# A change to a kernel

A Trainium2 kernel in raw Bass. Each change is traced through the code before it is run; then its result is given, and at the end why.

## The inputs

From the reference program:

~~~python
D_MODEL = 1024
BATCH = 1
SEQ = 256
DEPTH = 1
MEM_LEN = 256
EPS = 1e-6
D_FF = 2816
FFN_RES_WEIGHT = 0.5
CONV_A_WIDTH = D_MODEL
CONV_A_K = 3
SSM_D_INNER = 2 * D_MODEL
SSM_HEAD_DIM = 64
SSM_HEADS = SSM_D_INNER // SSM_HEAD_DIM
SSM_GROUPS = 4
SSM_STATE = 128
SSM_CONV_K = 4
SSM_CHUNK = 128
SSM_CONV_CH = SSM_D_INNER + 2 * SSM_GROUPS * SSM_STATE
XATTN_HEADS = 4
XATTN_HEAD_DIM = D_MODEL // XATTN_HEADS
XATTN_SCALE = 1.0 / math.sqrt(XATTN_HEAD_DIM)
IN_SIZES = (CONV_A_WIDTH, CONV_A_WIDTH, CONV_A_WIDTH,
            SSM_D_INNER, SSM_CONV_CH, SSM_HEADS,
            D_MODEL, D_MODEL)
D_IN_PROJ = sum(IN_SIZES)
IN_SPLITS = tuple(int(v) for v in np.cumsum(IN_SIZES)[:-1])
DEPTH_2 = 2
N_A_LAYERS = DEPTH_2 // 2
N_B_LAYERS = DEPTH_2 - N_A_LAYERS
GDN_HEADS = 6
GDN_DK = 128
GDN_DV = 128
GDN_QK_W = GDN_HEADS * GDN_DK
GDN_V_W = GDN_HEADS * GDN_DV
CONV_K = 4
CHUNK = 64
SWA_HEADS = 12
SWA_KV_HEADS = 2
SWA_DH = 64
SWA_GROUP = SWA_HEADS // SWA_KV_HEADS
def setup_inputs(seed=0):
    out = dict(first_inputs(seed))
    for name, value in second_inputs(seed + 1).items():
        if name != "x":
            out[name + "_2"] = value
    return out
def setup_inputs(seed=0):
    import zlib
    import numpy as np
    out = dict(_drawn_inputs(seed))
    spreads = {}
    factors = {'ffn1_norm': 3.738,
     'ssm_conv_b': 3.065,
     'ssm_d': 6.445,
     'ssm_norm': 4.315,
     'xattn_norm': 8.0,
     'mem_norm': 8.0,
     'ffn2_norm': 6.115,
     'ln_mix_2': 3.074,
     'ln_ffn_2': 2.882,
     'ln_mem_2': 8.0,
     'gdn_norm_2': 5.333,
     'swa_sinks_2': 43.401,
     'ln_kv_2': 8.0}
    for name, (base, spread) in spreads.items():
        noise = np.random.default_rng([zlib.crc32(name.encode()), seed]).standard_normal(out[name].shape)
        drawn = base * np.exp(spread * noise) if base else spread * noise
        out[name] = jnp.asarray(drawn.astype(out[name].dtype))
    for name, factor in factors.items():
        out[name] = (out[name] * factor).astype(out[name].dtype)
    return out
~~~

## The kernel

This version passes the check below. Parts that the changes do not touch are left out, as marked.

~~~python
from contextlib import ExitStack
import numpy as np
import concourse.bass as bass
from concourse import mybir
F32 = mybir.dt.float32
F32R = mybir.dt.float32r
I32 = mybir.dt.int32
ALU = mybir.AluOpType
ACT = mybir.ActivationFunctionType
AX = mybir.AxisListType
P = 128
S = 256
D = 1024
# ... lines 14 to 16 left out
EPS = 1e-6
# ... lines 18 to 46 left out
PIECES, P0, G0, A0 = [], {}, {}, {}
_g = _a = 0
for _name, _n, _kind in ORDER:
    P0[_name], G0[_name], A0[_name] = len(PIECES), _g, _a
# ... lines 51 to 59 left out
NPIECE = len(PIECES)
assert NPIECE == 2 * NCHUNK
RAW, HI = 10, 6
# ... lines 63 to 78 left out
GS = 12
LEVELS = [2, 4, 8, 16, 32, 64]
# ... lines 81 to 85 left out
U0 = {}
_u = 0
for _name, _n in SMALL:
    U0[_name] = _u
# ... lines 90 to 107 left out
STAT = {"ffn0": 0}
for _i, _name in enumerate(NORM):
    STAT[_name] = _i + 1
# ... lines 111 to 118 left out
def build(nc, x_in, mem_in, mem2_in, pos_in, w_in, par_in, ident_in, ones_in, tri_in, lvl_in, rope_in,
          band_in, out):
    ctx = ExitStack()
    with ctx:
        at = [(nc.sbuf_base + 31) // 32 * 32]
        names = [0]
        def place(name, shape, dt, kb):
            names[0] += 1
            return nc.alloc_sbuf_tensor_at(f"{name}_{names[0]}", shape, dt, offset=at[0] + int(kb * 1024))
        raw = place("raw", [P, RAW, 1024], F32, 0)
        w_lo = place("w_lo", [P, RAW, 1024], F32R, 0)
        w_hi = place("w_hi", [P, HI, 1024], F32R, 40)
# ... lines 131 to 133 left out
        HB = 88
        h_hi = place("h_hi", [P, FT, S], F32R, HB)
        h_lo = place("h_lo", [P, FT, S], F32R, HB + 22)
        WB = HB + 44
        CB = WB + 68
# ... lines 139 to 164 left out
        y_a = place("y_a", [P, 2, D], F32, WB + 40)
        xbc = place("xbc", [P, 24, S], F32, WB)
        z = place("z", [P, 2, 2048], F32, WB + 24)
        sgb = place("sgb", [P, 2, D], F32, WB + 48)
# ... lines 169 to 176 left out
        v_n = place("v_n", [P, 2, D], F32, WB + 56)
# ... lines 178 to 188 left out
        lt = place("lt", [P, 6, 384], F32, WB + 38)
# ... lines 190 to 192 left out
        grow = [place("grow", [P, S], F32, HB + i) for i in range(7)]
        lrow = place("lrow", [P, S], F32, HB + 8)
        brow = place("brow", [P, S], F32, HB + 9)
# ... lines 196 to 201 stand in the diff
        iE = [place("iE", [P, GS, P], F32, HB + 18 + 6 * i) for i in range(2)]
        gdec = place("gdec", [P, 6, 384], F32, HB + 24)
        lvl = place("lvl", [P, 7, P], F32, HB + 33)
# ... lines 205 to 233 left out
        raw_landed = [sem(f"raw_landed{i}") for i in range(RAW)]
        hi_made, split_done, piece_done, row_free = sem("hi_made"), sem("split_done"), sem("piece_done"), sem("row_free")
        unit_done, unit_free = sem("unit_done"), sem("unit_free")
        s0_done, acc_part, x_up, x_turned, x_in_done = sem("s0_done"), sem("acc_part"), sem("x_up"), sem("x_turned"), sem("x_in_done")
        n_sq, n_sd, n_rs, n_xn, n_t, n_hi, n_lo = [sem(f"norm_{s}") for s in ("sq", "sd", "rs", "xn", "t", "hi", "lo")]
# ... lines 239 to 245 stand in the diff
                  "go_sum", "go_root", "go_rs", "go_hi", "rope_tab", "rope_sin", "rope_t", "gain_diag", "out_made",
                  "out_done"):
            sem(s)
        W = sems
        def bank_of(u):
            return bank[5 + u % 3]
        def done(stage, n=None):
            return P0[stage] + 2 * (NUM[stage] if n is None else n)
# ... lines 254 to 257 left out
        def stat_of(name, what):
            o = 6 * (STAT[name] % 2) + 2 * ("sum", "root", "rstd").index(what)
            return stats[:, o:o + 2]
        def turn_banks(name):
            if name in ("xattn", "ffn1", "ffn2", "ffn3", "mix_a", "out"):
                return [4, 5, 6, 7]
            g = G0[{"mix": "gate_a", "kv": "kv_v"}[name]]
            return [(g + 2) % 4, (g + 3) % 4, 4, 5]
        def proj_bank(name, s, p):
            if name == "wo1":
                return bank[(G0["mq1"] + s + p * (3 - 2 * s)) % 4]
            return bank[4 + 2 * s + p] if name == "mix" else bank[[FB[0], FB[2], FB[1], TB][2 * s + p]]
# ... lines 270 to 295 left out
        def run(steps):
            for _ in steps:
# ... lines 298 to 308 left out
        block = ctx.enter_context(nc.Block())
        @block.sync
        def _(sp):
            for q, (c, h) in enumerate(PIECES):
                if q == 2:
                    sp.wait_ge(W["loaded_x0"], 16)
                if q >= RAW:
                    sp.wait_ge(piece_done, q - RAW + 1)
                sp.dma_start(raw[:, q % RAW, :], w_in[c][:, 1024 * h:1024 * h + 1024]).then_inc(raw_landed[q % RAW], 16)
            for q in range(4):
# ... lines 319 to 345 stand in the diff
            def row_stage(name, hi, lo, ready=None, tiles=2, sub=None, halves=(0, 1)):
                j0, n = sub or (0, NUM[name])
                for j in range(j0, j0 + n):
# ... lines 349 to 353 left out
                    for h in halves:
                        q = P0[name] + 2 * j + h
                        pe.wait_ge(split_done, q + 1)
                        for t in range(tiles):
                            for k in range(4):
                                if ready and j == j0 and t == 0:
                                    ready(4 * h + k)
                                a = slice(k * S + t * P, k * S + t * P + P)
                                w1, w0, kt = w_hi[:, q % HI, a], w_lo[:, q % RAW, a], 4 * h + k
# ... lines 363 to 367 left out
            def nat_piece(name, j, h, b, hi, lo, between=None, ready=None):
                q = P0[name] + 2 * j + h
                pe.wait_ge(split_done, q + 1)
                for s in range(2):
# ... lines 372 to 375 left out
                    for k in range(4):
                        kt, c, a = 4 * h + k, slice(k * S, k * S + S), slice(s * P, s * P + P)
                        mm(b[:, s, :], hi[:, kt, a], w_hi[:, q % HI, c], start=kt == 0 and s == 0, stop=False, skip_group_check=True)
                        mm(b[:, s, :], hi[:, kt, a], w_lo[:, q % RAW, c], start=False, stop=False, skip_group_check=True)
                        m = mm(b[:, s, :], lo[:, kt, a], w_hi[:, q % HI, c], start=False, stop=kt == KT - 1 and s == 1, skip_group_check=True)
# ... lines 381 to 393 left out
            def pair_stage(name, hi, lo, ready=None, between=None, sub=None):
                for p, h in sub or [(p, h) for p in range(NUM[name] // 2) for h in range(2)]:
                    q = P0[name] + 4 * p + 2 * h
                    pe.wait_ge(split_done, q + 2)
# ... lines 398 to 408 left out
            def acc_stage(name, ready, first=None, halfway=None, at=None, lead=0):
# ... lines 410 to 416 left out
                for q in range(lead):
                    pe.wait_ge(split_done, P0[name] + q + 1)
# ... lines 419 to 423 left out
                for q in range(n - 2):
                    if at and q == at[0]:
                        at[1]()
                    if q >= lead:
                        pe.wait_ge(split_done, P0[name] + q + 1)
# ... lines 429 to 435 left out
                pe.wait_ge(split_done, P0[name] + n)
# ... lines 437 to 446 left out
            def proj_stage(name, hi, lo, ready, halfway=None, pairs=(0, 1)):
                for p in pairs:
                    for h, s in ((0, 0), (0, 1), (1, 0), (1, 1)) if p == 0 else ((0, 0), (1, 0), (0, 1), (1, 1)):
                        q = P0[name] + 4 * p + 2 * h
                        if s == 0:
                            pe.wait_ge(split_done, q + 2)
# ... lines 453 to 459 left out
            def first_pair(name, hi, lo, kts, ready):
                for kt in kts:
                    q = P0[name] + 2 * (kt // 4)
                    if kt in (6, 0):
                        pe.wait_ge(split_done, q + 2)
# ... lines 465 to 509 left out
            def ffn(f, between, ready, before_down=None, halfway=None):
# ... lines 511 to 513 left out
                for j in range(11):
                    for h in range(2):
                        q = P0[name] + 4 * j + 2 * h
                        pe.wait_ge(split_done, q + 2)
# ... lines 518 to 585 left out
            pair_stage("short_out", h_hi, h_lo, lambda s, kt: pe.wait_ge(W["short_lo"], kt // 2 + 1))
# ... lines 587 to 594 left out
            for j in range(12):
                row_stage("xbc", u_hi, u_lo, sub=(j, 1))
                if j == 6:
                    b = start_unit(U0["cols"])
                    pe.wait_ge(W["row_step"], len(ROW_STEPS))
# ... lines 600 to 607 left out
            def y_heads(hg):
# ... lines 609 to 613 left out
                pe.wait_ge(W["decay"], hg + 1)
                pe.wait_ge(W["x_d"], hg + 1)
# ... lines 616 to 627 left out
                m.then_inc(W["y_mm"], 1)
# ... lines 629 to 678 left out
            proj_stage("mix", u_hi, u_lo, lambda s, kt: pe.wait_ge(W["m_lo"], 2 * s + kt // 4 + 1))
# ... lines 680 to 779 left out
            for li, lev in enumerate(LEVELS):
                last = li == len(LEVELS) - 1
                for n in range(3):
                    b = start_unit(U0[f"inv{lev}"] + n)
                    pe.wait_ge(unit_free, U0[f"inv{lev}"] + n - 2)
                    pe.wait_ge(W["lev_p"], 2 * li + 2)
# ... lines 786 to 788 left out
                for n in range(3):
                    pe.wait_ge(W["lev_q"], 3 * li + n + 1)
                    if li:
                        pe.wait_ge(W["lev_x"], 1 + 3 * (li - 1) + n + 1)
# ... lines 793 to 836 left out
            first_pair("wo0", u_hi, u_lo, [6], lambda s, kt: pe.wait_ge(unit_free, out_unit("matt0", 1) + 1))
# ... lines 838 to 845 left out
            first_pair("wo0", u_hi, u_lo, range(6), lambda s, kt: pe.wait_ge(unit_free, on + 2 * s + kt // 3 + 1))
# ... lines 847 to 850 left out
            def kv_ready(s):
                pe.wait_ge(n_lo, 16 * SPL["kv"] + 8 * s + 8)
# ... lines 853 to 953 left out
            heads_out(7)
            wo1_tiles(4, 5)
            proj_stage("wo1", h_hi, h_lo, None, lambda: turn("ffn3", 0), pairs=(1,))
# ... lines 957 to 962 stand in the diff
            def col(name, i=0, p0=0, p1=P):
                return par[p0:p1, PC[name] + i:PC[name] + i + 1]
            def load(dst, src, s):
# ... lines 966 to 972 left out
            fed = [0]
            def feed(n):
                for q in range(fed[0], min(n, NPIECE)):
                    act.wait_ge(raw_landed[q % RAW], 16 * (q // RAW) + 16)
                    if q >= HI:
                        act.wait_ge(piece_done, q - HI + 1)
                    fn(w_hi[:, q % HI, :], raw[:, q % RAW, :], ACT.Copy).then_inc(hi_made, 1)
                fed[0] = max(fed[0], min(n, NPIECE))
            def after(q):
                feed(q + 1 + HI)
            def square(name, s):
                if name == "ffn0":
                    act.wait_ge(x_in_done, 2 * s + 2)
                else:
                    act.wait_ge(x_up, x_at(name, s))
                if s:
# ... lines 989 to 997 stand in the diff
                    a = slice(512 * k4, 512 * k4 + 512)
                    fn(xn[:, s, a], x[:, s, a], ACT.Identity, scale=stat_of(name, "rstd")[:, s:s + 1]).then_inc(n_xn, 1)
            def hi_part(name, s, gain, dst=u_hi, turn=None):
                for kt in range(KT):
# ... lines 1002 to 1005 left out
                    fn(dst[:, kt, s * P:s * P + P], turned(turn or name, s, kt), ACT.Identity, scale=col(gain, kt)).then_inc(n_hi, 1)
# ... lines 1007 to 1010 left out
            def mem_root(k, r, b):
                act.wait_ge(m_sum, k + 1)
                fn(r[:], b[:, 0, :], ACT.Sqrt, bias=col("eps"), scale=P / D).then_inc(m_sd, 1)
# ... lines 1014 to 1020 left out
            def ffn(f, early, before_down=None):
                name, norm = f"ffn{f}_up", f"ffn{f}"
                def gate(j, s):
# ... lines 1024 to 1030 left out
                    fn(act_g[j % 2][:, s, :], bank[FB[r % 3]][:, 0, :], ACT.Silu,
                       scale=stat_of(norm, "rstd")[:, s:s + 1]).then_inc(W["ffn_act"], 1)
                for j in range(11):
                    a = P0[name] + 4 * j
                    after(a - 1)
                    if j == 0:
                        early()
                        act.wait_ge(n_rs, 2 * STAT[norm] + 2)
# ... lines 1039 to 1077 left out
            for kt in range(KT):
                if kt % 4 == 0:
                    act.wait_ge(W[f"loaded_x{kt // 4}"], 16)
                fn(u_hi[:, kt, :], xf[:, kt, :], ACT.Identity, scale=col("ffn1_norm", kt)).then_inc(n_hi, 2)
# ... lines 1082 to 1145 left out
            def beside(j):
# ... lines 1147 to 1151 left out
                if j == 7:
                    act.wait_ge(W["row_step"], len(ROW_STEPS))
                    act.dma_start(acs_dram, rows[7][0:32, :]).then_inc(W["scratch"], 16)
# ... lines 1155 to 1165 left out
            def bc_load(hg):
                if hg >= 2:
                    act.wait_ge(W["seg"], hg - 1)
                src = acs_dram[4 * hg:4 * hg + 4, :].rearrange("h s -> (h s)").rearrange("(o n) -> o n", o=1)
                act.dma_start(bc[hg % 2][:].rearrange("p h s -> p (h s)"), src.to_broadcast([P, 4 * S])).then_inc(W[f"bc_landed{hg % 2}"], 16)
            def decays(hg):
                act.wait_ge(W["seg"], hg + 1)
                fn(dec[hg % 3][:], dec[hg % 3][:], ACT.Exp).then_inc(W["seg_exp"], 1)
                if hg + 2 < NHG:
                    bc_load(hg + 2)
            def y_square(g):
                for c in range(2):
                    i = 2 * g + c
                    act.wait_ge(W["y_gated"], i + 1)
# ... lines 1180 to 1182 left out
                fn(ostat[:, 1, a], ostat[:, 0, a], ACT.Sqrt, bias=col("eps"), scale=1.0 / 512).then_inc(W["g_sd"], 1)
# ... lines 1184 to 1191 left out
            act.wait_ge(W["scratch"], 16)
# ... lines 1193 to 1224 left out
            act.wait_ge(W["y_mm"], 8)
# ... lines 1226 to 1270 left out
            def mem2_norm():
                mem_squares(1, sq_main)
                for n in range(2):
                    act.wait_ge(unit_done, U0["gfin"] + n + 1)
                    fn(gfin[:, 512 * n:512 * n + 512], flat(bank_of(U0["gfin"] + n)), ACT.Copy, scale=float(P)).then_inc(unit_free, 1)
# ... lines 1276 to 1296 left out
            def l2(j):
# ... lines 1298 to 1310 left out
                if j == 7:
                    act.wait_ge(W["gl_sum"], 6)
                    fn(lrow[0:38, :], bank[NB][0:38, 0, :], ACT.Sqrt, bias=col("eps", 0, 0, 38)).then_inc(W["gl_root"], 1)
# ... lines 1314 to 1328 left out
            for li, lev in enumerate(LEVELS):
                for n in range(3):
                    u = U0[f"inv{lev}"] + n
                    act.wait_ge(unit_done, u + 1)
                    if li:
                        act.wait_ge(W["s_step"], 3 * (li - 1) + n + 1)
# ... lines 1335 to 1343 left out
            def o_root(n):
                act.wait_ge(W["go_sum"], n + 1)
                fn(ostat[:, 1, 3 * n:3 * n + 3], ostat[:, 0, 3 * n:3 * n + 3], ACT.Sqrt, bias=col("eps"), scale=1.0 / P).then_inc(W["go_root"], 1)
# ... lines 1347 to 1355 left out
            for n in range(4):
                u, c, g = U0["on"] + n, n // 2, n % 2
                act.wait_ge(unit_done, u + 1)
                fn(u_hi[:, 3 * g:3 * g + 3, c * P:c * P + P], quads(bank_of(u), 3), ACT.Identity, scale=col("gdn_norm")).then_inc(W["go_hi"], 1)
# ... lines 1360 to 1402 left out
            for i in range(16):
                act.wait_ge(W["at_max"], h2 + i + 1)
                for c in range(2):
                    n = P if i >= 4 and c == 0 else S
                    m = fn(pr[i % 4][:, c, 0:n], score_banks[i % 3][:, c, 0:n], ACT.Exp, bias=stat(1, i)[:, c:c + 1], scale=0.125,
                           accum_out=stat(2, i)[:, c:c + 1])
                if i >= 4:
                    m = fn(stat(3, i), stat(1, i), ACT.Exp, bias=col("sinks", i - 4))
# ... lines 1411 to 1422 left out
            square("ffn3", 0)
            hi_part("ffn3", 0, "ln_ffn_b")
            after(P0["wo1"] + 5)
            def ffn3_early():
                square("ffn3", 1)
                hi_part("ffn3", 1, "ln_ffn_b")
                root("ffn3")
            ffn(3, ffn3_early)
            for s in range(2):
                square("out", s)
                root("out", s)
                normalised("out", s)
            for s in range(2):
                for kt in range(KT):
# ... lines 1437 to 1451 stand in the diff
                for kt in range(KT):
                    if kt % 4 == 0:
                        dve.wait_ge(n_hi, 16 * SPL[name] + 8 * s + kt + 4)
                    v.scalar_tensor_tensor(out=lo[:, kt, a], in0=turned(turn, s, kt), scalar=col(gain, kt), in1=hi[:, kt, a].bitcast(F32),
                                           op0=ALU.mult, op1=ALU.subtract).then_inc(n_lo, 1)
            def add(change, s, d, scale=1.0):
# ... lines 1458 to 1467 left out
                a = slice(512 * d, 512 * d + 512)
                b = proj_bank(name, s, d) if KIND[name] == "proj" else bank[4 + 2 * s + d]
                v.scalar_tensor_tensor(out=x[:, s, a], in0=flat(b), scalar=scale, in1=x[:, s, a],
                                       op0=ALU.mult, op1=ALU.add).then_inc(x_up, 1)
            def hid_lo(f, j):
                dve.wait_ge(W["ffn_hi"], 11 * f + j + 1)
                a = slice(2 * j, 2 * j + 2)
                v.tensor_tensor(h_lo[:, a, :], bank[TB][:], h_hi[:, a, :].bitcast(F32), ALU.subtract).then_inc(W["ffn_lo"], 1)
            def ffn(f, before_down=None):
# ... lines 1477 to 1482 stand in the diff
                    for s in range(2):
                        dve.wait_ge(W["ffn_act"], 22 * f + 2 * j + s + 1)
                        v.scalar_tensor_tensor(out=hid[j % 2][:, s, :], in0=bank[FB[(2 * j + s) % 3]][:, 1, :],
                                               scalar=stat_of(norm, "rstd")[:, s:s + 1], in1=act_g[j % 2][:, s, :],
# ... lines 1487 to 1490 left out
            def copy_rows(stage, dst, j0=0, n=None):
                for j in range(j0, n if n is not None else NUM[stage]):
                    dve.wait_ge(piece_done, done(stage, j + 1))
                    v.tensor_copy(dst(j), bank[(G0[stage] + j) % 4][:]).then_inc(row_free, 1)
            def taps(stage, wname, dst, k, n, tap0, then=lambda j: None):
                cnt = tap0
                for j in range(n):
                    dve.wait_ge(W["conv_first"], (0 if stage == "xbc" else 12) + j + 1)
                    b = bank[(G0[stage] + j) % 4]
                    for d in range(1, k):
                        if d > 1:
                            dve.wait_ge(W["conv_tap"], cnt)
                        for t in range(2):
                            i = 2 * j + t
                            m = v.scalar_tensor_tensor(out=dst[:, i, d:S], in0=b[:, t, 0:S - d], scalar=col(wname, k * i + k - 1 - d),
# ... lines 1506 to 1531 left out
                do("sum", lambda: v.tensor_tensor(q[3], q[3], q[4], ALU.add))
# ... lines 1533 to 1541 left out
            def mem_norm(k, gain, sq, r, hi, lo):
                dve.wait_ge(m_sd, k + 1)
                v.reciprocal(r[:], r[:]).then_inc(m_rs, 1)
# ... lines 1545 to 1551 left out
                for q in range(4):
                    dve.wait_ge(mem_hi, 4 * k + q + 1)
                    a = slice(2 * q, 2 * q + 2)
                    v.tensor_tensor(lo[:, a, :], sq[:, a, :], hi[:, a, :].bitcast(F32), ALU.subtract).then_inc(mem_lo, 1)
# ... lines 1556 to 1560 left out
            def attention(stage, scale, probs, pt):
                heads, per, h0 = HEADS[stage], PER[stage], HEAD0[stage]
                seq = att_seq(len(heads), per)
                def row_max(i):
# ... lines 1565 to 1567 left out
                    if heads[i] == "s":
                        v.tensor_scalar(stat(1, i), stat(0, i), small[:, 44 + i:45 + i], -scale, ALU.max, ALU.mult).then_inc(W["at_max"], 1)
                    else:
                        v.tensor_scalar(stat(1, i), stat(0, i), -scale, None, ALU.mult).then_inc(W["at_max"], 1)
                def normalise(i):
# ... lines 1573 to 1576 left out
                    den_step(lambda: v.reciprocal(stat(5, i), stat(4 if heads[i] == "s" else 2, i)))
# ... lines 1578 to 1580 left out
                def evacuate(n):
# ... lines 1582 to 1587 left out
                    else:
# ... lines 1589 to 1594 left out
                        v.tensor_tensor(lo, o, hi.bitcast(F32), ALU.subtract).then_inc(unit_free, 1)
# ... lines 1596 to 1604 left out
                    if i + 2 < len(heads):
                        row_max(i + 2)
                    yield
# ... lines 1608 to 1613 stand in the diff
                dve.wait_ge(n_hi, 2 * kt + 2)
                v.scalar_tensor_tensor(out=u_lo[:, kt, :], in0=xf[:, kt, :], scalar=col("ffn1_norm", kt), in1=u_hi[:, kt, :].bitcast(F32),
                                       op0=ALU.mult, op1=ALU.subtract).then_inc(n_lo, 2)
            dve.wait_ge(W["loaded_const"], 48)
            for s in range(2):
# ... lines 1619 to 1633 stand in the diff
                g = G0["short_cv"] + 2 * j
                dve.wait_ge(piece_done, P0["short_cv"] + 4 * j + 4)
                dve.wait_ge(W["short_act"], j + 1)
                v.tensor_tensor(cv[:, 2 * j:2 * j + 2, :], ctmp[j % 2][:], bank[(g + 1) % 4][:], ALU.mult).then_inc(row_free, 2)
                dve.wait_ge(row_free, g + 2)
                for t in (2 * j, 2 * j + 1):
                    m = v.tensor_scalar(cc[:, t, :], cv[:, t, :], col("conv_a", 3 * t + 2), None, ALU.mult)
                m.then_inc(W["short_cv"], 1)
                for d in (1, 2):
                    dve.wait_ge(W["short_cv"], 3 * j + d)
                    for t in (2 * j, 2 * j + 1):
                        m = v.scalar_tensor_tensor(out=cc[:, t, d:S], in0=cv[:, t, 0:S - d], scalar=col("conv_a", 3 * t + 2 - d),
# ... lines 1646 to 1648 left out
            for j in range(4):
                a = slice(2 * j, 2 * j + 2)
# ... lines 1651 to 1653 left out
                v.tensor_tensor(h_lo[:, a, :], cc[:, a, :], h_hi[:, a, :].bitcast(F32), ALU.subtract).then_inc(W["short_lo"], 1)
            for p in range(2):
                for s in range(2):
# ... lines 1657 to 1660 left out
                    a = slice(512 * p, 512 * p + 512)
                    v.tensor_tensor(y_a[:, s, a], y_a[:, s, a], flat(bank[(G0["short_out"] + 2 * p + s) % 4]), ALU.mult).then_inc(row_free, 1)
            dve.wait_ge(piece_done, done("dt"))
            v.tensor_scalar(rows[0][0:32, :], bank[G0["dt"] % 4][0:32, 0, :], col("dt_bias", 0, 0, 32), None, ALU.add).then_inc(row_free, 1)
            dve.wait_ge(row_free, G0["dt"] + 1)
            widths = row_chain(W["row_step"], ROW_STEPS, rows, 32, 6, 7)
            SHARE = [1, 1, 3, 3, 4]
            def beside(j):
# ... lines 1669 to 1676 left out
                if 7 <= j < 11:
                    i = j - 7
                    for c in range(2):
                        u = U0["xn"] + 2 * i + c
                        dve.wait_ge(unit_done, u + 1)
                        v.tensor_tensor(x_dt[:, i, c, :].rearrange("p (h c) -> p h c", c=64),
                                        flat(bank_of(u)).rearrange("p (h c) -> p h c", c=64),
                                        cols[:, c, 8 * i:8 * i + 8].unsqueeze(2).to_broadcast([P, 8, 64]), ALU.mult).then_inc(unit_free, 1)
# ... lines 1685 to 1689 left out
            def seg(hg):
                dve.wait_ge(W[f"bc_landed{hg % 2}"], 16 * (hg // 2 + 1))
                if hg >= 3:
                    dve.wait_ge(W["y_mm"], hg - 2)
# ... lines 1694 to 1697 left out
                m.then_inc(W["seg"], 1)
            def y_gate(g):
                dve.wait_ge(W["y_mm"], 2 * g + 2)
                a = slice(512 * g, 512 * g + 512)
                for c in range(2):
                    v.tensor_tensor(z[:, c, a], z[:, c, a], flat(y_bank(g, c)), ALU.mult).then_inc(W["y_gated"], 1)
            def y_norm(g):
                dve.wait_ge(W["g_sd"], g + 1)
                a, b = slice(2 * g, 2 * g + 2), slice(512 * g, 512 * g + 512)
                v.reciprocal(ostat[:, 2, a], ostat[:, 1, a]).then_inc(W["g_rs"], 1)
# ... lines 1708 to 1720 left out
            for hg in range(NHG):
                for t in (2 * hg, 2 * hg + 1):
                    m = v.tensor_scalar(xbc[:, t, :], xbc[:, t, :], col("ssm_d", t), None, ALU.mult)
                m.then_inc(W["x_d"], 1)
                if hg >= 4 and hg % 2 == 0:
                    y_lo(hg // 2 - 2)
                dve.wait_ge(W["seg_exp"], hg + 1)
                v.tensor_tensor(dec[hg % 3][:], dec[hg % 3][:], cbm[:, hg // 2:hg // 2 + 1, :].to_broadcast([P, 4, 384]), ALU.mult).then_inc(W["decay"], 1)
# ... lines 1729 to 1732 left out
                if hg + 2 < NHG:
                    seg(hg + 2)
# ... lines 1735 to 1742 left out
            def merge(s, d):
                i = 2 * s + d
                dve.wait_ge(*((acc_part, A0["ssm_out"] + i + 1) if i < 3 else (piece_done, done("ssm_out"))))
                b, a = flat(bank[4 + i]), slice(512 * d, 512 * d + 512)
# ... lines 1747 to 1749 left out
            def merged_lo(i):
                s, d = i // 2, i % 2
                dve.wait_ge(W["m_hi"], i + 1)
                v.tensor_tensor(four(u_lo, d, s), quads(bank[4 + i]), four(u_hi, d, s).bitcast(F32), ALU.subtract).then_inc(W["m_lo"], 1)
# ... lines 1754 to 1759 left out
            merged_lo(2)
            merged_lo(3)
            copy_rows("mem_k", lambda j: k_t[:, 2 * j:2 * j + 2, :], 1)
# ... lines 1763 to 1771 stand in the diff
                        dve.wait_ge(piece_done, P0["mem_v"] + 4 * p + 4)
                    else:
                        dve.wait_ge(s0_done, S0["mem_v"] + p + 1)
                    v.tensor_copy(v_n[:, s, 512 * p:512 * p + 512], flat(bank[(G0["mem_v"] + 2 * p + s) % 4])).then_inc(row_free, 1)
            values(0)
            lo_part("xattn", 0, "xattn_norm")
            lo_part("xattn", 1, "xattn_norm")
# ... lines 1779 to 1781 left out
            add("xo", 0, 0)
            add("xo", 1, 0)
            add("xo", 0, 1)
# ... lines 1785 to 1791 stand in the diff
            def mem2_norm():
                mem_norm(1, "ln_mem_2", sq_main, rs_mem, um_hi, um_lo)
# ... lines 1794 to 1800 stand in the diff
            for i in range(4):
# ... lines 1802 to 1809 stand in the diff
                if s:
                    dve.wait_ge(piece_done, done("mem2v"))
                else:
# ... lines 1813 to 1816 left out
                if s == 0:
                    lo_part("mix_a", 1, "ln_mix_a")
# ... lines 1819 to 1821 left out
            chain(dve, W["g_step"], GDN_STEPS, "bias",
                  lambda: v.tensor_scalar(grow[0][0:6, :], b[0:6, 0, :], col("gdn_dt_bias", 0, 0, 6), None, ALU.add))
# ... lines 1824 to 1828 left out
            for p0 in (0, 32):
                m = v.tensor_copy(pick[p0:p0 + 6, :, :], ident[p0:p0 + 6, p0:p0 + 6].unsqueeze(2).to_broadcast([6, 6, P]))
# ... lines 1831 to 1833 left out
            def beside(j):
                if j < 5:
                    for _ in range(SHARE[j]):
                        next(gates)
                if j == 5:
                    chain(dve, W["g_step"], GDN_STEPS, "bone", lambda: v.tensor_scalar(grow[5][32:38, :], grow[6][32:38, :], 1.0, None, ALU.add))
                    chain(dve, W["g_step"], GDN_STEPS, "brec", lambda: v.reciprocal(grow[6][32:38, :], grow[5][32:38, :]))
                if j == 7:
                    dve.wait_ge(W["gl_root"], 1)
                    v.reciprocal(lrow[0:38, :], lrow[0:38, :]).then_inc(W["gl_rs"], 1)
# ... lines 1844 to 1880 left out
            for n in range(4):
                u, c, h0 = U0["vb"] + n, n // 2, 3 * (n % 2)
                dve.wait_ge(unit_done, u + 1)
                v.tensor_tensor(vb[:, c, h0:h0 + 3, :], quads(bank_of(u), 3),
                                cf[:, 64 * c + 32 + h0:64 * c + 35 + h0].unsqueeze(2).to_broadcast([P, 3, P]), ALU.mult).then_inc(unit_free, 1)
            for n in range(3):
                dve.wait_ge(W["gexp"], n + 1)
                v.tensor_tensor(gdec[:, 2 * n:2 * n + 2, :], gdec[:, 2 * n:2 * n + 2, :],
                                tri[:].unsqueeze(1).to_broadcast([P, 2, 384]), ALU.mult).then_inc(W["gdecay"], 1)
            dve.wait_ge(W["gdecay"], 3)
            for n in range(12):
                u, h = U0["la"] + n, n // 2
                dve.wait_ge(unit_done, u + 1)
                v.tensor_tensor((lt if n % 2 == 0 else a_t)[:, h, :], flat(bank_of(u))[:, 0:384], gdec[:, h, :], ALU.mult).then_inc(unit_free, 1)
            dve.wait_ge(unit_free, U0["x0"])
            dve.wait_ge(W["loaded_lvl"], 16)
            for c in range(2):
                v.tensor_tensor(iE[0][:, 6 * c:6 * c + 6, :], lt[:, :, 256 * c:256 * c + P],
                                lvl[:, 0:1, :].to_broadcast([P, 6, P]), ALU.mult).then_inc(W["lev_e"], 1)
            dve.wait_ge(W["lev_e"], 2)
            v.tensor_tensor(iY[:], ident[:].unsqueeze(1).to_broadcast([P, GS, P]), iE[0][:], ALU.subtract).then_inc(W["lev_x"], 1)
# ... lines 1902 to 1906 left out
            for li, lev in enumerate(LEVELS):
                last = li == len(LEVELS) - 1
                u0 = U0[f"inv{lev}"]
                for n in range(3):
                    a = slice(4 * n, 4 * n + 4)
                    dve.wait_ge(W["s_step"], 3 * li + n + 1)
                    if not last:
                        v.tensor_tensor(iX[:, a, :], iX[:, a, :], quads(bank_of(u0 + n)), ALU.subtract).then_inc(unit_free, 1)
                        v.tensor_tensor(iY[:, a, :], iY[:, a, :], quads(bank[n]), ALU.subtract).then_inc(W["lev_x"], 1)
                    else:
                        v.tensor_tensor(iY[:, a, :], iY[:, a, :], quads(bank[n]), ALU.subtract).then_inc(unit_free, 1)
# ... lines 1918 to 1925 left out
            for n in range(2):
                u = U0["lv"] + n
                dve.wait_ge(unit_done, u + 1)
                v.tensor_tensor(r1[:, 3 * n:3 * n + 3, :], vb[:, 1, 3 * n:3 * n + 3, :], quads(bank_of(u), 3), ALU.subtract).then_inc(unit_free, 1)
# ... lines 1930 to 1939 left out
            def o_gated(n):
# ... lines 1941 to 1943 left out
                v.reciprocal(r, ostat[:, 1, 3 * n:3 * n + 3]).then_inc(W["go_rs"], 1)
# ... lines 1945 to 1961 left out
            for n in range(4):
                u, c, g = U0["on"] + n, n // 2, n % 2
                dve.wait_ge(W["go_hi"], n + 1)
                a = slice(c * P, c * P + P)
                v.scalar_tensor_tensor(out=u_lo[:, 3 * g:3 * g + 3, a], in0=quads(bank_of(u), 3), scalar=col("gdn_norm"),
                                       in1=u_hi[:, 3 * g:3 * g + 3, a].bitcast(F32), op0=ALU.mult, op1=ALU.subtract).then_inc(unit_free, 1)
            add("wo0", 0, 0)
            add("wo0", 1, 0)
            add("wo0", 0, 1)
# ... lines 1971 to 1977 stand in the diff
                c1 = 6.28125
                c2 = float(np.round((two_pi - c1) * 2 ** 20)) / 2 ** 20
                c3 = two_pi - c1 - c2
# ... lines 1981 to 1988 left out
                do(v.tensor_scalar(a1, a0, col("inv_freq"), None, ALU.mult))
# ... lines 1990 to 1996 left out
                do(v.tensor_tensor(a2, a0, a1, ALU.add))
                do(v.tensor_scalar(a2, a2, pi, -pi, ALU.min, ALU.max))
            ffn(2, angles)
# ... lines 2000 to 2009 stand in the diff
            for t in (kz, vz, mkz, mvz):
                v.memset(t[:], 0.0).then_inc(W["zeroed"], 1)
            dve.wait_ge(piece_done, done("kv_v"))
# ... lines 2013 to 2017 left out
            def rope(n):
# ... lines 2019 to 2022 left out
                v.tensor_tensor(rtmp[0][:], b[:], cs[:, 0:1, :].to_broadcast([P, 2, S]), ALU.mult).then_inc(W["rope_cs"], 1)
                v.tensor_tensor(rtmp[1][:], b[:], cs[:, 1:2, :].to_broadcast([P, 2, S]), ALU.mult).then_inc(W["rope_cs"], 1)
# ... lines 2025 to 2040 left out
            def reciprocal(i):
                dve.wait_ge(W["at_exp"], h2 + i + 1)
                if i >= 4:
                    den_step(lambda: v.tensor_tensor(stat(4, i), stat(2, i), stat(3, i), ALU.add))
                v.reciprocal(stat(5, i), stat(4 if i >= 4 else 2, i)).then_inc(W["at_rec"], 1)
# ... lines 2046 to 2058 left out
            def out_lo(o):
                u, t = att2_unit("O", o), out_tile("att2", o)
                dve.wait_ge(W["at_hi"], OUT0["att2"] + o + 1)
                v.tensor_tensor(h_lo[:, t, :], bank_of(u)[:, 0, :], h_hi[:, t, :].bitcast(F32), ALU.subtract).then_inc(unit_free, 1)
# ... lines 2063 to 2078 left out
            for i in range(16):
                reciprocal(i)
# ... lines 2081 to 2095 left out
            add("wo1", 0, 0)
            add("wo1", 1, 0)
            add("wo1", 0, 1)
# ... lines 2099 to 2112 stand in the diff
    tri = np.zeros((P, 384), np.float32)
    keep = (i[None, :] >= i[:, None]).astype(np.float32)
    tri[:, 0:P], tri[:, P:2 * P], tri[:, 2 * P:] = keep, 1.0, keep
    lvl = np.zeros((P, 7, P), np.float32)
    for n in range(7):
        k, c = i[:, None] >> n, i[None, :] >> n
        lvl[:, n, :] = (c % 2 == 1) & (k == c - 1)
# ... lines 2120 to 2124 left out
    inv = np.zeros((P, 1), np.float32)
    freq = np.float32(500000.0) ** (-np.arange(0, 16, 2, dtype=np.float32) / np.float32(16))
    for o in (0, 64):
        inv[o:o + 8, 0] = freq
        inv[o + 8:o + 16, 0] = freq
# ... lines 2130 to 2132 left out
    return np.eye(P, dtype=np.float32), np.full((P, P), 1.0 / P, np.float32), tri, lvl, rot, inv, band
# ... lines 2134 to 2136 left out
def _accs(w):
    n = w.shape[0] // (2 * P)
    return w.reshape(n, 2, P, D).transpose(0, 2, 1, 3).reshape(n, P, CH)
# ... lines 2140 to 2147 left out
def kernel(**inputs):
# ... lines 2149 to 2151 left out
    ident, ones, tri, lvl, rot, inv, band = _constants()
# ... lines 2153 to 2160 left out
    kv = t["w_kv_2"]
# ... lines 2162 to 2206 left out
~~~

## The check

Each version is built for the chip and then run in the instruction-level simulator with its race detector on. The run must end, and the outputs must be finite and agree with the reference within bounds. A version can fail by a data race, a semaphore race, a deadlock, NaN or inf, wrong values, a read of memory that it has not written, or a refusal by the build. The simulator fills memory that was never written with NaN and refuses most reads of bytes that still belong to an earlier tile.

## Change 1, to the kernel above

~~~diff
--- before.py
+++ after.py
@@ -196,6 +196,7 @@
         pick = place("pick", [P, 6, P], F32, HB + 18)
         ones_at = place("ones_at", [P, 76], F32, CB + 7.3125)
         ostat = place("ostat", [P, 3, 12], F32, CB + 7.625)
+        minus_half = place("minus_half", [P, 2], F32, CB + 7.78125)
         iX = place("iX", [P, GS, P], F32, HB)
         iY = place("iY", [P, GS, P], F32, HB + 6)
         iQ = place("iQ", [P, GS, P], F32, HB + 12)
@@ -239,7 +240,7 @@
         m_sq, m_sum, m_sd, m_rs, m_t, mem_hi, mem_lo = [sem(f"mem_{s}") for s in ("sq", "sum", "sd", "rs", "t", "hi", "lo")]
         for s in ("loaded_x0", "loaded_x1", "loaded_par", "loaded_const", "loaded_mem", "loaded_mem2", "loaded_lvl", "loaded_pos", "loaded_band",
                   "ffn_act", "ffn_t", "ffn_hi", "ffn_lo", "short_act", "short_cv", "conv_tap", "conv_first", "conv_act", "short_hi",
-                  "short_lo", "row_step", "scratch", "bc_landed0", "bc_landed1", "seg", "seg_exp", "decay", "x_d", "y_mm", "y_gated",
+                  "short_lo", "row_step", "scratch", "bc_landed0", "bc_landed1", "seg", "half_set", "seg_exp", "decay", "x_d", "y_mm", "y_gated",
                   "g_sq", "g_sd", "g_rs", "g_n", "y_t", "y_hi", "y_lo", "mg_part", "merged", "mg_t", "m_hi", "m_lo", "at_score",
                   "at_max", "at_row", "at_exp", "at_den", "at_p", "at_hi", "sink_up", "band_up", "at_rec", "rope_cs", "zeroed", "mem_heads", "s_step", "gl_sq", "gl_sum",
                   "gl_root", "gl_rs", "picks", "g_step", "gseg", "gexp", "gdecay", "lev_e", "lev_p", "lev_q", "lev_x", "go_sq",
@@ -319,27 +320,6 @@
                 sp.wait_ge(W["out_made"], 8 + 2 * q + 2)
                 sp.dma_start(out[:, 2 * q:2 * q + 2, :], out_t[:, 2 * q:2 * q + 2, :]).then_inc(W["out_done"], 16)
             sp.wait_ge(W["out_done"], 64)
-        @block.gpsimd
-        def _(pool):
-            def lows(a, n):
-                for q in range(a, n):
-                    pool.wait_ge(hi_made, q + 1)
-                    nc.gpsimd.tensor_tensor(w_lo[:, q % RAW, :], raw[:, q % RAW, :],
-                                            w_hi[:, q % HI, :].bitcast(F32), ALU.subtract).then_inc(split_done, 1)
-            lows(0, P0["wo0"])
-            pool.wait_ge(W["loaded_lvl"], 16)
-            pool.wait_ge(unit_free, U0["x0"])
-            def level(i):
-                for c in range(2):
-                    nc.gpsimd.tensor_tensor(iE[i % 2][:, 6 * c:6 * c + 6, :], lt[:, :, 256 * c:256 * c + P],
-                                            lvl[:, i:i + 1, :].to_broadcast([P, 6, P]), ALU.mult).then_inc(W["lev_p"], 1)
-            level(1)
-            for li, lev in enumerate(LEVELS[:-1]):
-                if li < 4:
-                    lows(P0["wo0"] + li, P0["wo0"] + li + 1)
-                pool.wait_ge(unit_done, U0[f"inv{lev}"] + 3)
-                level(li + 2)
-            lows(P0["wo0"] + 4, NPIECE)
         @block.tensor
         def _(pe):
             mm = nc.tensor.matmul
@@ -957,6 +937,7 @@
             ffn(3, lambda s: turn("ffn3", 1) if s == 0 else None, split_ready("ffn3"))
             turn("out", 0, xn)
             turn("out", 1, xn)
+        norm_at = {}
         @block.scalar
         def _(act):
             fn = nc.scalar.activation
@@ -989,9 +970,7 @@
                     act.wait_ge(n_sq, 2 * STAT[name] + 1)
                 fn(junk[name][:], x[:, s, :], ACT.Square, accum_out=stat_of(name, "sum")[:, s:s + 1]).then_inc(n_sq, 1)
             def root(name, s=None):
-                a = slice(0, 2) if s is None else slice(s, s + 1)
-                act.wait_ge(n_sq, 2 * STAT[name] + (2 if s is None else s + 1))
-                fn(stat_of(name, "root")[:, a], stat_of(name, "sum")[:, a], ACT.Sqrt, bias=col("eps"), scale=1.0 / D).then_inc(n_sd, 2 if s is None else 1)
+                norm_at[name, s] = fed[0]
             def normalised(name, s):
                 act.wait_ge(n_rs, 2 * STAT[name] + s + 1)
                 for k4 in range(2):
@@ -1437,15 +1416,57 @@
                     if kt % 4 == 0:
                         act.wait_ge(n_t, 4 * TURN["out"] + 2 * s + kt // 4 + 1)
                     fn(out_t[:, kt, s * P:s * P + P], turned("out", s, kt), ACT.Identity, scale=col("ln_final_2", kt)).then_inc(W["out_made"], 1)
+        @block.gpsimd
+        def _(pool):
+            made = [0]
+            def lows(n):
+                for q in range(made[0], n):
+                    pool.wait_ge(hi_made, q + 1)
+                    nc.gpsimd.tensor_tensor(w_lo[:, q % RAW, :], raw[:, q % RAW, :],
+                                            w_hi[:, q % HI, :].bitcast(F32), ALU.subtract).then_inc(split_done, 1)
+                made[0] = max(made[0], n)
+            def rstd(name, s=None):
+                a = slice(0, 2) if s is None else slice(s, s + 1)
+                lows(norm_at[name, s])
+                pool.wait_ge(n_sq, 2 * STAT[name] + (2 if s is None else s + 1))
+                nc.gpsimd.tensor_scalar(stat_of(name, "root")[:, a], stat_of(name, "sum")[:, a], 1.0 / D, EPS, ALU.mult, ALU.add).then_inc(n_sd, 2 if s is None else 1)
+                pool.wait_ge(n_sd, 2 * STAT[name] + (2 if s is None else s + 1))
+                nc.gpsimd.tensor_tensor(stat_of(name, "rstd")[:, a], stat_of(name, "root")[:, a], minus_half[:, a], ALU.pow).then_inc(n_rs, 2 if s is None else 1)
+            pool.wait_ge(W["half_set"], 1)
+            rstd("ffn0")
+            rstd("mix", 0)
+            rstd("mix", 1)
+            rstd("xattn", 0)
+            rstd("xattn", 1)
+            rstd("ffn1")
+            rstd("final")
+            rstd("mix_a", 0)
+            rstd("mix_a", 1)
+            lows(P0["wo0"])
+            pool.wait_ge(W["loaded_lvl"], 16)
+            pool.wait_ge(unit_free, U0["x0"])
+            def level(i):
+                for c in range(2):
+                    nc.gpsimd.tensor_tensor(iE[i % 2][:, 6 * c:6 * c + 6, :], lt[:, :, 256 * c:256 * c + P],
+                                            lvl[:, i:i + 1, :].to_broadcast([P, 6, P]), ALU.mult).then_inc(W["lev_p"], 1)
+            level(1)
+            for li, lev in enumerate(LEVELS[:-1]):
+                if li < 4:
+                    lows(P0["wo0"] + li + 1)
+                pool.wait_ge(unit_done, U0[f"inv{lev}"] + 3)
+                level(li + 2)
+            rstd("ffn2")
+            rstd("kv", 0)
+            rstd("kv", 1)
+            rstd("ffn3")
+            lows(NPIECE)
+            rstd("out", 0)
+            rstd("out", 1)
         @block.vector
         def _(dve):
             v = nc.vector
             def col(name, i=0, p0=0, p1=P):
                 return par[p0:p1, PC[name] + i:PC[name] + i + 1]
-            def rstd(name, s=None):
-                a = slice(0, 2) if s is None else slice(s, s + 1)
-                dve.wait_ge(n_sd, 2 * STAT[name] + (2 if s is None else s + 1))
-                v.reciprocal(stat_of(name, "rstd")[:, a], stat_of(name, "root")[:, a]).then_inc(n_rs, 2 if s is None else 1)
             def lo_part(name, s, gain, hi=u_hi, lo=u_lo, turn=None):
                 turn = turn or name
                 a = slice(s * P, s * P + P)
@@ -1477,6 +1498,7 @@
                 name, norm = f"ffn{f}_up", f"ffn{f}"
                 if G0[name]:
                     dve.wait_ge(row_free, G0[name])
+                dve.wait_ge(n_rs, 2 * STAT[norm] + 2)
                 for j in range(11):
                     if j:
                         hid_lo(f, j - 1)
@@ -1608,6 +1630,7 @@
                 for n in range(n, len(seq)):
                     evacuate(n)
                     yield
+            v.memset(minus_half[:], -0.5).then_inc(W["half_set"], 1)
             dve.wait_ge(W["loaded_par"], 16)
             v.tensor_scalar(small[:, 48:60], par[:, PC["sinks"]:PC["sinks"] + 12], 8.0, None, ALU.mult).then_inc(W["sink_up"], 1)
             for kt in range(KT):
@@ -1619,15 +1642,12 @@
                 for d in range(2):
                     dve.wait_ge(x_turned, 2 * s + d + 1)
                     v.tensor_copy(x[:, s, 512 * d:512 * d + 512], flat(bank[4 + 2 * s + d])).then_inc(x_in_done, 1)
-            rstd("ffn0")
             ffn(0)
             add("ffn0_down", 0, 0, 0.5)
             add("ffn0_down", 0, 1, 0.5)
             add("ffn0_down", 1, 0, 0.5)
-            rstd("mix", 0)
             add("ffn0_down", 1, 1, 0.5)
             lo_part("mix", 0, "mix_norm")
-            rstd("mix", 1)
             lo_part("mix", 1, "mix_norm")
             dve.wait_ge(row_free, G0["short_cv"])
             for j in range(4):
@@ -1763,9 +1783,7 @@
             add("mix", 0, 0)
             add("mix", 1, 0)
             add("mix", 0, 1)
-            rstd("xattn", 0)
             add("mix", 1, 1)
-            rstd("xattn", 1)
             def values(p):
                 for s in range(2):
                     if s:
@@ -1785,7 +1803,6 @@
             lo_part("ffn1", 0, "ffn2_norm")
             add("xo", 1, 1)
             lo_part("ffn1", 1, "ffn2_norm")
-            rstd("ffn1")
             for kt in range(KT):
                 m = v.tensor_scalar(gdiag[:, kt, :], ident[:], col("final_norm", kt), None, ALU.mult)
             m.then_inc(W["gain_diag"], 1)
@@ -1794,7 +1811,6 @@
             ffn(1, mem2_norm)
             for i in range(4):
                 add("ffn1_down", i // 2, i % 2, 0.5)
-            rstd("final")
             dve.wait_ge(n_rs, 2 * STAT["final"] + 2)
             dve.wait_ge(unit_free, U0["bacols"])
             dve.wait_ge(x_up, 4 * UPDATES.index("final"))
@@ -1802,8 +1818,6 @@
                 s, a = i // 2, slice(512 * (i % 2), 512 * (i % 2) + 512)
                 v.scalar_tensor_tensor(out=x[:, s, a], in0=x[:, s, a], scalar=stat_of("final", "rstd")[:, s:s + 1], in1=gfin[:, a],
                                        op0=ALU.mult, op1=ALU.mult).then_inc(x_up, 1)
-            rstd("mix_a", 0)
-            rstd("mix_a", 1)
             copy_rows("mem2k", lambda j: mk[j][:])
             lo_part("mix_a", 0, "ln_mix_a")
             for s in range(2):
@@ -1971,7 +1985,6 @@
             lo_part("ffn2", 0, "ln_ffn_a")
             add("wo0", 1, 1)
             lo_part("ffn2", 1, "ln_ffn_a")
-            rstd("ffn2")
             def angles():
                 n = [0]
                 two_pi, pi = 2 * np.pi, 3.1415925
@@ -2000,10 +2013,8 @@
             add("ffn2_down", 0, 0)
             add("ffn2_down", 0, 1)
             add("ffn2_down", 1, 0)
-            rstd("kv", 0)
             add("ffn2_down", 1, 1)
             lo_part("kv", 0, "ln_kv_2", h_hi, h_lo)
-            rstd("kv", 1)
             lo_part("kv", 1, "ln_kv_2", h_hi, h_lo)
             lo_part("mix_b", 0, "ln_mix_b", turn="kv")
             lo_part("mix_b", 1, "ln_mix_b", turn="kv")
@@ -2099,14 +2110,11 @@
             lo_part("ffn3", 0, "ln_ffn_b")
             add("wo1", 1, 1)
             lo_part("ffn3", 1, "ln_ffn_b")
-            rstd("ffn3")
             ffn(3)
             add("ffn3_down", 0, 0)
             add("ffn3_down", 0, 1)
             add("ffn3_down", 1, 0)
-            rstd("out", 0)
             add("ffn3_down", 1, 1)
-            rstd("out", 1)
     return nc
 def _constants():
     i = np.arange(P)
~~~

### Trace

1. Hunks in order.
- `minus_half` [P,2] F32 at CB+7.78125.
- New semaphore `half_set`.
- The gpsimd block leaves its old place.
- `norm_at = {}` is added before the scalar block.
- ACT `root` now only records `fed[0]`; its Sqrt, its `n_sq` wait and its `n_sd` increment go.
- A gpsimd block after the scalar block gets `lows(n)` with a cursor, `rstd` (tensor_scalar, then pow), and ten norms interleaved with the levels.
- DVE `rstd` and its `n_sd` wait go.
- DVE `ffn` gains `dve.wait_ge(n_rs, 2 * STAT[norm] + 2)`.
- DVE gains the memset of -0.5.
- The DVE calls for ffn0, mix, xattn, ffn1, final, mix_a, ffn2, kv, ffn3 and out go.

2. Bytes of `minus_half`. `ostat` starts at CB+7.625 and is 3\*12\*4 = 144 bytes, ending at CB+7.765625. `minus_half` starts 16 bytes later and ends at CB+7.7890625. `ones_at` ends near 7.61. CB = 88+44+68 = 200 KiB, so the end is 212776 bytes above the rounded base. Against 208 KiB = 212992 bytes, 216 bytes remain for that base, whose value is not printed. The end moves 24 bytes past `ostat`. Other CB neighbours are left out, so no overlap can be shown or excluded.

3. Is each operand written and legal? DVE memsets both columns, incrementing `half_set`; Pool waits for 1 before its first norm. Stats, `minus_half` and outputs are fp32 tensors from SBUF placements, so Pool touches no PSUM. `s=1` slices are one column on all three tensors. The Trainium skill does not say whether Pool's tensor_tensor accepts pow; nothing printed refuses it. Numerically (sum/D + EPS)^-0.5 is the old 1/sqrt(sum/D + eps); with EPS = 1e-6 the base is positive.

4. Does Pool see its own root? Same-engine order is not a fence between cores, but `pool.wait_ge(n_sd, ...)` follows the tensor_scalar. For ffn0 it adds 2, wait is 2. For mix s=0 it adds 1, wait 3; s=1 gives 4. In Pool's call order out, at STAT 9, waits for 19 and 20. This needs NORM to follow the call order; the absolute `n_rs` counts were already tied to it, though NORM itself is left out. The other printed users of `n_sd` are gone.

5. Does `norm_at` exist when read? It is filled by ACT's `root`, whose block stands first. Printed calls include `root("ffn3")` and `root("out", s)`, with keys ("ffn3", None) and ("out", 0/1), matching Pool's. Other root calls are left out.

6. Can Pool wait for something that needs a later split? Take ffn0: `after(-1)` feeds 6 pieces, `early()` records. With early containing root as ffn3's does, the key holds 6. Pool runs lows 0..5, each waiting `hi_made` that ACT issues before that point, then waits `n_sq` 2, also issued by ACT before it. If a square needs PE work, ACT itself reaches the square only with pieces already fed; all of those are at most `norm_at`, hence already split. So Pool waits only for ACT work ahead of the root point. Middle, ffn2: its squares need the wo0 updates, whose pieces ACT must have fed earlier; `lows(norm_at)` covers them. Last, ffn3: same rule; then `lows(NPIECE)` precedes out, whose squares need all down pieces split. No cycle there.

7. Level loop. Old: `lows(P0["wo0"] + li, P0["wo0"] + li + 1)`. New: `lows(P0["wo0"] + li + 1)` after the cursor reached P0["wo0"]; li=0 makes piece P0, li=3 makes P0+3, li=4 none. The `loaded_lvl`, `unit_free` and `unit_done` waits are kept. Norm mix_a precedes this part and ffn2 follows, matching the solver's place in DVE order. The cursor prevents repeated splits, so `split_done` keeps one increment per piece.

8. Readers of rstd. In ffn, ACT waits `n_rs` 2\*STAT+2. DVE used to write rstd itself; now Pool does, and the added line is outside the j loop ahead of every read of `stat_of(norm, "rstd")`. For `final`, the kept `dve.wait_ge(n_rs, 2 * STAT["final"] + 2)` serves. `normalised` waits per s. All are closed.

9. Slot reuse by parity. ffn0 and xattn share slots. Could Pool overwrite xattn's rstd while DVE reads ffn0's? Pool waits ACT's xattn square, which waits `x_up` from DVE adds later than all ffn0 reads; ACT's own ffn0 reads precede its square. Could ACT's xattn square overwrite the sum Pool reads for ffn0? ACT waited for `n_rs` 2, raised after Pool consumed it. For final against ffn2, DVE's in-place x updates come after its n_rs wait and before any ffn2 square. Ordered.

10. Removed DVE waits also ordered x writes against ACT squares. `add("ffn0_down", 0, 0, 0.5)` writes x that ffn0's square read. Chain: square, `n_sq`, Pool, `n_rs`, DVE's wait in ffn. ffn3 is alike. For mix, xattn and kv, DVE's `lo_part` waits `n_hi`; the turned rows derive from `xn`, which ACT makes after `n_rs`. The final update waits `n_rs` directly.

11. Other bytes the removed waits may have protected: `junk[name]`, written by the square. After xattn, `values(0)` writes `v_n`; after ffn1, `gdiag` is written; after mix_a, `copy_rows("mem2k", ...)` writes `mk`. These writes no longer follow an `n_sd` wait. For `v_n` and `mk`, overlap with junk would be a race, but junk's placement is left out. That remains the least covered place, with no demonstrated fault.

12. Weighing. No printed cycle, missing count or unordered printed access was found. The riskiest new access is DVE's read of Pool's rstd in `ffn`, closed by the added `dve.wait_ge(n_rs, 2 * STAT[norm] + 2)`. Residual risk is a hidden junk alias, a hidden neighbour of `minus_half`, or refusal of pow. The forecast is a pass.

Verdict before the run: it passes the check (chance of passing: 77 in 100).

### Result

The version passed the check. It also gave the right result on a Trainium2 chip.

## Why change 1 passed

A near version deadlocked:

~~~text
DeadlockException: Deadlock detected!
simulate(): machine quiescent with 12 timeline(s) still parked — deadlock:
  Core 0: DVE waits for PE, PE waits for PL, PL waits for DVE.
  Core 0: DVE is stuck at I-14167 (TensorCopy, kernel.py:1643): x_turned (Sem119) is 0 and must be >= 1. PE I-1171 (Matmult, kernel.py:559) would add 1, but comes 16 instructions after I-1151, where PE is stuck; 3 more instructions would add to it.
  Core 0: PE is stuck at I-1151 (EventSemaphore, just before kernel.py:370): split_done (Sem111) is 0 and must be >= 2. PL I-13119 (TensorTensor, kernel.py:1425) would add 1, but comes 1 instruction after I-13118, where PL is stuck; 473 more instructions would add to it.
[cut]
~~~

From that version to this one:

~~~diff
--- before.py
+++ after.py
@@ -1631,4 +1631,5 @@
                     evacuate(n)
                     yield
+            v.memset(minus_half[:], -0.5).then_inc(W["half_set"], 1)
             dve.wait_ge(W["loaded_par"], 16)
             v.tensor_scalar(small[:, 48:60], par[:, PC["sinks"]:PC["sinks"] + 12], 8.0, None, ALU.mult).then_inc(W["sink_up"], 1)
@@ -1642,5 +1643,4 @@
                     dve.wait_ge(x_turned, 2 * s + d + 1)
                     v.tensor_copy(x[:, s, 512 * d:512 * d + 512], flat(bank[4 + 2 * s + d])).then_inc(x_in_done, 1)
-            v.memset(minus_half[:], -0.5).then_inc(W["half_set"], 1)
             ffn(0)
             add("ffn0_down", 0, 0, 0.5)
~~~

The place most easily broken is the start of Pool's queue. `pool.wait_ge(W["half_set"], 1)` now stands ahead of every split, because `rstd("ffn0")` calls the first `lows(...)`. So `half_set` must be raised by something that needs no split.

Here DVE's memset of `minus_half` is placed before `dve.wait_ge(W["loaded_par"], 16)`, with no printed semaphore wait of the vector block before it. Pool passes, makes the pieces, `split_done` rises, and PE can go on to the turns of x.

The near version had the memset just before `ffn(0)`, after the loop with `dve.wait_ge(x_turned, 2 * s + d + 1)`. Its message gives the cycle. DVE is stuck at that TensorCopy with `x_turned` 0. PE, which would add 1, is stuck 16 instructions earlier on `split_done` >= 2. Pool is stuck one instruction before the TensorTensor that would add to `split_done`. The printed part of the message does not name Pool's semaphore; "PL waits for DVE" and the only lines that differ make it `half_set`.

The deciding rule comes from the code and the message: each engine runs its own stream in order, so a wait at the head of a queue holds all work behind it.

The trace in hindsight. The decisive pair is in steps 3 and 6, but neither closes it. Step 3 notes that Pool waits for `half_set` 1 without asking what DVE does before the memset.

Step 6 is false: "So Pool waits only for ACT work ahead of the root point." Pool also waits for DVE's `half_set`, before any split. That was the near version's cycle.

Step 12 is misplaced for the same reason: the riskiest new wait was `half_set`, closed by the memset's position, not the `n_rs` wait in `ffn`.

The byte sums in step 2 recount correctly. The result settles the doubts on pow, space, `junk` and `minus_half`'s neighbours for this version. Steps 2, 4, 5, 6, 10 and 11 leaned on left-out lines: neighbours, `NORM`, root calls, `early`, squares and turns, `junk`.

To carry over. When a wait is put at the head of a queue that also feeds another engine, check every wait that the signalling engine meets before its increment, and whether any of them needs work queued behind the new wait.
